# A change to a kernel

A Trainium2 kernel in raw Bass. Each change is traced through the code before it is run; then its result is given, and at the end why.

## The inputs

From the reference program:

~~~python
D_MODEL = 1024
BATCH = 1
SEQ = 512
DEPTH = 2
N_MIXERS = 2
MIX_WIDTH = D_MODEL
X_WIDTH = D_MODEL // 4
N_X_HEADS = 4
X_HEAD_DIM = X_WIDTH // N_X_HEADS
SEQ_MIX_WIDTH = MIX_WIDTH - X_WIDTH
LIN_HEAD_DIM = 128
N_LIN_HEADS = SEQ_MIX_WIDTH // LIN_HEAD_DIM
CONV_WIDTH = 4
CHUNK = 64
SB_HEAD_DIM = 64
N_SB_HEADS = SEQ_MIX_WIDTH // SB_HEAD_DIM
SB_BLOCK = 128
N_MEM = 256
D_FF = 4 * D_MODEL
EPS = 1e-6
N_A_LAYERS = (DEPTH + 1) // 2
N_B_LAYERS = DEPTH // 2
IN_A = 4 * SEQ_MIX_WIDTH + 2 * N_LIN_HEADS + X_WIDTH
IN_B = 3 * SEQ_MIX_WIDTH + X_WIDTH
DEPTH_2 = 1
HG_HEADS = 8
HG_DK = 128
HG_DV = D_MODEL // HG_HEADS
HG_KW = HG_HEADS * HG_DK
HG_VW = HG_HEADS * HG_DV
HG_CHUNK = 32
CONV_WIDTH_2 = D_MODEL
CONV_K = 31
IN_SIZES = (HG_KW, HG_KW, HG_VW, HG_VW, CONV_WIDTH_2, CONV_WIDTH_2, D_MODEL, D_MODEL)
IN_SPLITS = tuple(int(s) for s in np.cumsum(IN_SIZES)[:-1])
N_IN = sum(IN_SIZES)
PEER_HEADS = 8
PEER_NKEYS = 128
PEER_EXPERTS = PEER_NKEYS * PEER_NKEYS
def setup_inputs(seed=0):
    out = dict(first_inputs(seed))
    for name, value in second_inputs(seed + 1).items():
        if name != "x":
            out[name + "_2"] = value
    return out
def setup_inputs(seed=0):
    import zlib
    import numpy as np
    out = dict(_drawn_inputs(seed))
    spreads = {}
    factors = {'mem_norm': 3.521,
     'dt_bias_a': 8.0,
     'ada_b_2': 7.698,
     'norm1_g_2': 8.0,
     'lb_logits_2': 3.765,
     'hg_norm_g_2': 8.0,
     'conv_b_2': 64.0,
     'conv_ln_g_2': 64.0,
     'conv_ln_b_2': 64.0,
     'norm2_g_2': 40.023,
     'final_g_2': 7.812}
    for name, (base, spread) in spreads.items():
        noise = np.random.default_rng([zlib.crc32(name.encode()), seed]).standard_normal(out[name].shape)
        drawn = base * np.exp(spread * noise) if base else spread * noise
        out[name] = jnp.asarray(drawn.astype(out[name].dtype))
    for name, factor in factors.items():
        out[name] = (out[name] * factor).astype(out[name].dtype)
    return out
~~~

## The kernel

This version passes the check below. Parts that the changes do not touch are left out, as marked.

~~~python
from contextlib import ExitStack
import concourse.bass as bass
from concourse import mybir
F32 = mybir.dt.float32
F32R = mybir.dt.float32r
U32 = mybir.dt.uint32
ALU = mybir.AluOpType
ACT = mybir.ActivationFunctionType
AX_X = mybir.AxisListType.X
P = 128
SEQ = 512
D = 1024
DT = D // P
# ... lines 14 to 19 left out
MW = D - XW
# ... lines 21 to 37 left out
RING = 4
UNIT_K = 8
UNIT_N = 256
QUARTERS = 4
# ... lines 42 to 47 stand in the diff
NGRP = NROW // GROUP
BLK_GRP = NE // GROUP
EARLY = 168
LAG = 3
# ... lines 52 to 57 left out
WIDE_FOUR = 48
OUT_SLOTS = 6
# ... lines 60 to 66 left out
class Unit:
    def __init__(self, u, src, cols, slot, load, before):
        self.u, self.src, self.cols = u, src, cols
        self.slot, self.load, self.before = slot, load, before
        self.then, self.split, self.own, self.high, self.space = None, None, None, None, None
def build(nc, a, out):
    ctx = ExitStack()
    with ctx:
# ... lines 75 to 80 left out
        with nc.sbuf_tensor("split_normed", [P, DT, SEQ], F32R) as split_H:
            pass
        H = sb("normed", [P, DT, SEQ])
        with nc.sbuf_tensor("split_branch", [P, DT, SEQ], F32R) as split_Y:
            pass
        Y = sb("branch", [P, DT, SEQ])
        ARENA = 24960
        with nc.sbuf_tensor("split_arena", [P, ARENA], F32R) as split_arena:
# ... lines 89 to 114 left out
        at = 0
        for name, n in VROWS:
            voff[name] = at
            at += n
        VN = at
# ... lines 120 to 123 left out
        landed = [sem(f"weights_landed{i}") for i in range(RING)]
        half_done = sem("half_unit_done")
# ... lines 126 to 137 left out
        units = []
# ... lines 139 to 143 left out
        def unit(src, cols=UNIT_N, slot=None):
            slot = len(units) % RING if slot is None else slot
            held = slot_units[slot]
            u = Unit(len(units), src, cols, slot, len(held) + 1, held[-1] if held else None)
            held.append(u)
            units.append(u)
            return u
        def half_tile(u, half, bank):
            uses[bank] += 1
            return Tile(half_done, 2 * u.u + half + 1, bank, uses[bank])
# ... lines 154 to 165 left out
        def close_ada():
            first = ada_tiles[-1].end if ada_tiles else 0
            t = half_tile(ada_units[-1], 1, 5)
            t.first, t.end = first, 2 * len(ada_units)
            ada_tiles.append(t)
        def column_units(w, first, n, ada=False):
            us = []
            for j in range(n):
                us.append(unit(w[first // UNIT_N + j]))
# ... lines 175 to 195 left out
        memq_tiles = [[half_tile(uses_q, h, h) for h in range(2)]]
        split_halves, own_halves, high_halves = [0], [0], [0]
        def split_units(us, high=False):
            for u in us:
                u.split = split_halves[0]
                split_halves[0] += 2
                if high:
                    u.high = high_halves[0]
                    high_halves[0] += 2
                else:
                    u.own = own_halves[0]
                    own_halves[0] += 2
        IN_OUT, IN_MLP, IN_ATTN = (DT, 4 * DT), (2 * DT, 5 * DT), 3 * DT
        IN_WIDE, IN_MIXED, IN_MERGED = 6 * DT, 7 * DT, 8 * DT
        def plan_mlp(l):
            m = {"norm": aux(4), "first": len(units)}
            up, down = [a[w][4 * QUARTERS * l:4 * QUARTERS * (l + 1)] for w in ("w_up", "w_down")]
            for q in range(QUARTERS):
                uu = [unit(up[4 * q + j]) for j in range(4)]
                ut = [half_tile(u, h, 2 * j + h) for j, u in enumerate(uu) for h in range(2)]
                du = [unit(down[4 * q + j]) for j in range(4)]
# ... lines 217 to 224 stand in the diff
                    m["second"] = uu + du
            m["post"] = aux(4)
            return m
        qkv_units, qkv_tiles = [], []
        cross = [{"sc": [[] for _ in range(XH)], "turn": [[] for _ in range(XH)], "out": []}]
# ... lines 230 to 240 left out
        for i in range(4 * LH):
# ... lines 242 to 249 left out
            for what, x in beside(i):
                if what == "scores":
                    cross[0]["sc"][x] += [aux(4), aux(6)]
                elif what in ("turn0", "turn1"):
                    cross[0]["turn"][x].append(aux(7 if what == "turn0" else 4))
# ... lines 255 to 259 left out
        split_units(qkv_units, True)
# ... lines 261 to 294 left out
        def plan_out(w):
# ... lines 296 to 298 left out
            split_units(u, True)
            post.append(aux(4))
        plan_out(a["w_out"][0:D // UNIT_N])
        mlps = [plan_mlp(0)]
# ... lines 303 to 305 left out
        for first in [3 * MW] + [UNIT_N * j for j in range(3 * MW // UNIT_N)]:
            attn_all.append(unit(a["w_in_b"][first // UNIT_N]))
# ... lines 308 to 310 left out
        ub, sq_units, sv_units = attn_all[0], attn_all[1:1 + 2 * MW // UNIT_N], attn_all[1 + 2 * MW // UNIT_N:]
        memq_units.append([ub])
        memq_tiles.append([half_tile(ub, h, 2 + h) for h in range(2)])
        cross.append({"sc": [[] for _ in range(XH)], "turn": [[] for _ in range(XH)], "out": []})
        sq_tiles = []
        def plan_beside(l, i):
            for what, x in beside(i):
                if what == "scores":
                    cross[l]["sc"][x] += [aux(4), aux(6)]
                elif what in ("turn0", "turn1"):
                    cross[l]["turn"][x].append(aux(7 if what == "turn0" else 4))
                elif what == "out":
                    cross[l]["out"].append(aux(7))
        for j, u in enumerate(sq_units):
            for h in range(2):
                sq_tiles.append(half_tile(u, h, (2 * j + h) % 4))
# ... lines 327 to 334 left out
        attn_units = [ub] + sq_units
        split_units(attn_units[0:ATTN_OWN])
        split_units(attn_units[ATTN_OWN:], True)
# ... lines 338 to 353 left out
        mlps.append(plan_mlp(1))
# ... lines 355 to 358 left out
        for j in range(D // UNIT_N):
            for first, b in ((Z_CA, 0), (Z_CB, 2)):
                u = unit(w2[first // UNIT_N + j])
# ... lines 362 to 370 left out
        split_units(wide_units)
# ... lines 372 to 392 left out
        split_units(ya_units[0:2], True)
        split_units(ya_units[2:] + wo_units)
        wq = a["peer_wq_2"]
        last_norm = [aux(2), aux(3)]
        def query_unit(j, slot):
            return unit(wq[j], slot=slot)
        def held_unit(j, place, load):
            u = Unit(len(units), wq[j], UNIT_N, None, load, None)
            u.space = place
            units.append(u)
            return u
        def same_unit(u):
            v = Unit(len(units), None, u.cols, u.slot, u.load, None)
            v.space = u.space
            units.append(v)
            return v
        def reload_unit(j, slot, before):
            u = query_unit(j, slot)
# ... lines 411 to 422 left out
        first_tiles.append([half_tile(first_units[0], h, h) for h in range(2)])
# ... lines 424 to 436 left out
        def first(u):
# ... lines 438 to 441 left out
        first(reload_unit(5, 0, rest_units[0]))
        rest(2)
        first(reload_unit(6, 1, rest_units[1]))
        first(held_unit(7, 0, 2))
# ... lines 446 to 481 left out
        A_SMALL = (6 * LH + XT) * SEQ
# ... lines 483 to 486 left out
        spare = region(A_SMALL + 2 * SEQ, 8)
        pool512 = [Y[:, i, :] for i in range(8)] + [spare[:, i, :] for i in range(8)]
# ... lines 489 to 498 left out
        gc_tok = tok[:, 1, :].rearrange("p (n h) -> p n h", h=LH)
        bg_tok = tok[:, 2, :].rearrange("p (n h) -> p n h", h=LH)
        kdec_tok = tok[:, 3, :].rearrange("p (h n) -> p h n", n=TT)
        chunk_decay = tok[:, 4, :].rearrange("p (h n) -> p h n", n=TT)
# ... lines 503 to 514 stand in the diff
        MIX_ORDER = list(range(MT, DT)) + list(range(MT))
        mixed_in = each(H)[0:MT] + each(memq_f)
        low_in = each(split_H)[0:MT] + cross_lo
        high_in = [each(split_region(4 * LH * SEQ, DT)), each(split_region(A_SMALL + 2 * SEQ, DT))]
        def column_w(n):
            at = (A_SMALL + 2 * SEQ, A_SMALL + 6 * SEQ, 4 * LH * SEQ + DT * SEQ)[n % 3]
            return split_arena[:, at:at + 1024], split_arena[:, at + 1024:at + 2048]
        def branch_w(n):
            n -= out_units[1][0].split
            hi, lo = ((6 * LH * SEQ - 1024, A_SMALL), (M_HID, M_HID + 1024), (M_HID + 2048, M_HID + 3072))[n % 3]
            return split_arena[:, hi:hi + 1024], split_arena[:, lo:lo + 1024]
        branch_ws = [column_w, branch_w]
# ... lines 527 to 533 stand in the diff
        stick_tmp = Y[:, 0:TT, :]
        attn_last = (arena[:, A_SMALL + 7 * SEQ:A_SMALL + 8 * SEQ], rstd[:, 1, 0:3 * P], sqb[:, 1, 0:2 * P],
                     sqb[:, 1, 2 * P:3 * P])
        attn_of = [[attn_f[:, TT * i + j, j * P:] for j in range(TT)] for i in range(2)] + [attn_last]
        below = [[Y[:, TT + 2 * i + j, :] for j in range(2)] for i in range(2)]
# ... lines 539 to 558 left out
        def wide_w(n):
            n -= wide_units[0].split
            at = F2 + 2048 * (n % 2) if n >= WIDE_FOUR or n % 4 < 2 else A2 + 3 * DT * SEQ + 2048 * (n % 2)
            return split_arena[:, at:at + 1024], split_arena[:, at + 1024:at + 2048]
        y_split = split_Y[:, :, :].rearrange("p a n -> p (a n)")
        def out_w(n):
            n -= ya_units[0].split
            if n == 1:
                at = A2 + 2 * DT * SEQ + 2048
                return split_arena[:, at:at + 1024], split_arena[:, A2 + 2 * SEQ:A2 + 2 * SEQ + 1024]
            slot = n % OUT_SLOTS if n >= OUT_SLOTS else n if n < 2 else 2 + n % 4
            if slot >= 4:
                return y_split[:, 2048 * (n % 2):2048 * (n % 2) + 1024], y_split[:, 2048 * (n % 2) + 1024:2048 * (n % 2 + 1)]
            at = A2 + 2 * DT * SEQ + 2048 * (n % 2) if slot < 2 else F2 + 2048 * (n % 2)
            return split_arena[:, at:at + 1024], split_arena[:, at + 1024:at + 2048]
# ... lines 574 to 637 left out
        split_hi = sem("weight_high_ready")
        split_ready = sem("weight_split_ready")
        high_ready = sem("weight_high_part_ready")
        in_high = sem("input_high_ready")
        in_split = sem("input_split_ready")
# ... lines 643 to 698 left out
        def free(pe, t):
            if t.use > 1:
                pe.wait_ge(bank_out[t.bank], t.use - 1)
# ... lines 702 to 722 left out
        def raw(u):
            return ring[:, u.slot, :].rearrange("p (k n) -> p k n", n=UNIT_N)
# ... lines 725 to 738 left out
        search_end = {k: at + pace * (PIECES - 1) for k, (at, pace) in search_at.items()}
# ... lines 740 to 744 left out
        def _(sp):
            sp.dma_start(mem_f, a["mem"]).then_inc(s_mem, 16)
            def load(u):
                if u.before and u.before.split is not None:
                    sp.wait_ge(split_ready, u.before.split + 2)
                elif u.before:
                    sp.wait_ge(half_done, 2 * (u.before.u + 1))
                sp.dma_start(ring[:, u.slot, 0:u.src.shape[1]], u.src).then_inc(landed[u.slot], 16)
            def load_mlp(l):
                up, down = [a[w][4 * QUARTERS * l:4 * QUARTERS * (l + 1)] for w in ("w_up", "w_down")]
                with sp.Fori(0, QUARTERS) as i:
                    for j, u in enumerate(mlps[l]["units"]):
                        src = up[bass.ds(i * 4 + j, 1)] if j < 4 else down[bass.ds(i * 4 + (j - 4), 1)]
                        sp.wait_ge(half_done, i * 16 + 2 * (u.before.u + 1))
                        sp.dma_start(ring[:, u.slot, :], src.rearrange("o p n -> p (o n)")).then_inc(landed[u.slot], 16)
            load(units[0])
            for i, s_ in enumerate(s_x):
                sp.dma_start(X[:, 4 * i:4 * i + 4, :], a["x"][:, 4 * i:4 * i + 4, :]).then_inc(s_, 16)
            for u in units[1:mlps[0]["first"]]:
                load(u)
            load_mlp(0)
            for u in units[mlps[0]["first"] + 8 * QUARTERS:mlps[1]["first"]]:
                load(u)
            load_mlp(1)
            for u in units[mlps[1]["first"] + 8 * QUARTERS:ya_units[0].u]:
                load(u)
            sp.wait_ge(half_done, 2 * (wide_units[-1].u + 1))
# ... lines 772 to 775 left out
            for h in range(HH):
                sp.wait_ge(h_kd, h + 1)
                sp.dma_start(zga_f[:, h, :], gates_dram[DT + h]).then_inc(zga_back, 16)
                if h % 2:
                    load(ya_units[h // 2])
# ... lines 781 to 783 left out
            for u in wo_units:
                load(u)
            for u in first_units[0:2]:
                load(u)
            sp.wait_ge(half_done, 2 * (wo_units[-1].u + 1))
# ... lines 789 to 793 left out
            for u in first_units[FIRST:PH - 1]:
                load(u)
            sp.wait_ge(half_done, 2 * (rest_units[2].u + 1))
# ... lines 797 to 804 left out
        def _(pool):
# ... lines 806 to 828 left out
            def scale_modulation(u):
                pool.wait_ge(landed[u.slot], 16 * u.load)
                pool.tensor_tensor(raw(u), raw(u), bc_last(c_col[:], UNIT_N), ALU.mult).then_inc(mod_scaled, 1)
            def low_half(u, h, w):
                hi, lo = [x.rearrange("p (k n) -> p k n", n=P) for x in w(u.split + h)]
                pool.wait_ge(high_ready, u.high + h + 1)
                pool.tensor_tensor(lo, raw(u)[:, :, h * P:(h + 1) * P], f32(hi), ALU.subtract).then_inc(split_ready, 1)
            pool.wait_ge(ada_ready, 1)
            for j, u in enumerate(qkv_units):
# ... lines 838 to 840 left out
                for h in range(2):
                    low_half(u, h, column_w)
# ... lines 843 to 854 left out
            def split_half(u, h, w, waits, at):
                part = raw(u)[:, :, h * P:(h + 1) * P]
                hi, lo = [x.rearrange("p (k n) -> p k n", n=P) for x in w(u.split + h)]
                for s_, v in waits:
                    pool.wait_ge(s_, v)
                pool.tensor_tensor(hi, part, bc_mid(ones[:], DT), ALU.mult).then_inc(split_hi, 1)
                pool.wait_ge(split_hi, at)
# ... lines 862 to 891 stand in the diff
                back = QT if i < 4 else i - 3 if i < WIDE_FOUR + 2 else i - 1
                waits = [(landed[u.slot], 16 * u.load), (half_done, 2 * wide_units[0].u + (back if i >= 4 else -back))]
                if i == 3:
                    waits.append((in_split, IN_WIDE + DT))
                split_half(u, h, wide_w, waits, u.own + h + 1)
            pool.wait_ge(half_done, 2 * (wide_units[-1].u + 1))
            for h in range(HH):
# ... lines 899 to 913 left out
                if h == HH - 3:
                    low_half(ya_units[0], 0, out_w)
                elif h == HH - 2:
                    pool.wait_ge(in_split, IN_MIXED + HH - 4)
                    low_half(ya_units[0], 1, out_w)
            pool.wait_ge(h_qd, HH)
            low_half(ya_units[1], 0, out_w)
            pool.wait_ge(in_split, IN_MIXED + HH)
            low_half(ya_units[1], 1, out_w)
            for i, (u, h) in enumerate(((u, h) for u in ya_units[2:] + wo_units for h in range(2)), 4):
                t = hg[HH - 1]["o"]
                place = ((bank_out[t.bank], t.use) if i < OUT_SLOTS else
                         (half_done, 2 * ya_units[0].u + i + 1 - (4 if 8 <= i < 10 else OUT_SLOTS)))
                split_half(u, h, out_w, ((landed[u.slot], 16 * u.load), place), u.own + h + 1)
            for r in range(NROW):
# ... lines 929 to 934 left out
                elif slot_of[r] >= 8:
                    pool.wait_ge(half_done, 2 * (rest_units[rest_order[-1]].u + 1))
# ... lines 937 to 940 left out
        def _(pe):
# ... lines 942 to 966 left out
            def block_of(u, k, c, n=P):
                if u.space is not None:
                    return held_blocks[u.space][k][:, c:c + n]
                return ring[:, u.slot, k * u.cols + c:k * u.cols + c + n]
            def query_landed(u):
                pe.wait_ge(landed[u.slot] if u.space is None else held_landed[u.space], 16 * u.load)
            def project(us, tiles, rhs, width=SEQ, ready=None):
                for j, u in enumerate(us):
                    pe.wait_ge(landed[u.slot], 16 * u.load)
# ... lines 976 to 978 left out
            def product(u, h, t, rhs, width=SEQ, ready=None):
# ... lines 980 to 984 left out
                m.then_inc(half_done, 1)
            def modulation(u):
# ... lines 987 to 989 left out
                c = 2 * u.ada - t.first
# ... lines 991 to 993 left out
                for h in range(2):
                    pe.matmul(psum[t.bank][:, c + h:c + h + 1], mod_part[u.layer][:, u.ada % 2, h * P:(h + 1) * P], ones[:, 0:1],
                              start=True, stop=True).then_inc(half_done, 1)
# ... lines 997 to 999 left out
            def turn(t, parts):
                free(pe, t)
                at = 0
                for src in parts:
                    r, c = src.shape
                    m = pe.transpose(psum[t.bank][0:c, at:at + r], src, ident[0:r, 0:r])
                    at += r
# ... lines 1007 to 1017 left out
            def cross_turn(l, x, mt):
                pe.wait_ge(prob_ready, XH * l + x + 1)
                turn(cross[l]["turn"][x][mt], [prob_of[l][:, n, mt * P:(mt + 1) * P] for n in range(TT)])
            def cross_value(l, x):
# ... lines 1022 to 1024 left out
                for mt in range(2):
                    have(pe, cross[l]["turn"][x][mt])
# ... lines 1027 to 1043 left out
            def split_steps(n, w, t, a_hi, a_lo, k, first, last):
                hi, lo = [x.rearrange("p (k n) -> p k n", n=P)[:, k, :] for x in w(n)]
                pe.matmul(psum[t.bank][:], hi, a_hi[k], start=first, stop=False)
                pe.matmul(psum[t.bank][:], lo, a_hi[k], start=False, stop=False)
                return pe.matmul(psum[t.bank][:], hi, a_lo[k], start=False, stop=last)
            def split_product(u, h, w, t, a_hi, a_lo, ready=None, order=range(DT)):
                for i, k in enumerate(order):
                    if ready:
                        ready(i)
                    m = split_steps(u.split + h, w, t, a_hi, a_lo, k, i == 0, i == DT - 1)
                m.then_inc(half_done, 1)
            def split_first(us, w, tiles, a_hi, a_lo, ready, order=range(DT), part=slice(0, DT)):
                for i, k in list(enumerate(order))[part]:
                    ready(i)
                    for j, t in enumerate(tiles):
                        if t is None:
                            continue
                        if i == 0:
                            pe.wait_ge(split_ready, us[0].split + j + 1)
                            free(pe, t)
                        m = split_steps(us[0].split + j, w, t, a_hi, a_lo, k, i == 0, i == DT - 1)
                        if i == DT - 1:
                            m.then_inc(half_done, 1)
            def split_out(l):
                us, tiles, w = out_units[l], out_tiles[l], branch_ws[l]
                split_first(us, w, tiles[0:2], high_in[l], low_in, lambda i: pe.wait_ge(in_split, IN_OUT[l] + i + 1), MIX_ORDER)
                for j, t in enumerate(tiles):
                    if j >= 2:
                        u, h = us[j // 2], j % 2
                        pe.wait_ge(split_ready, u.split + h + 1)
                        free(pe, t)
                        split_product(u, h, w, t, high_in[l], low_in, None, MIX_ORDER)
# ... lines 1076 to 1108 stand in the diff
            def memory_keys(l, ready=None):
                project([kv_units[l][0]], key_tiles[l], normed_mem, NMEM, ready)
            def memory_values(l, between=None):
                uv = kv_units[l][1]
                pe.wait_ge(landed[uv.slot], 16 * uv.load)
                for n in range(2):
# ... lines 1115 to 1121 left out
                    m.then_inc(half_done, 1)
# ... lines 1123 to 1128 left out
            pe.wait_ge(landed[head_unit.slot], 16 * head_unit.load)
# ... lines 1130 to 1133 left out
            m.then_inc(half_done, 2)
            pre[0] += 1
            project(memq_units[0], memq_tiles[0], normed_x)
# ... lines 1137 to 1142 left out
            for t in memq_tiles[0]:
# ... lines 1144 to 1146 left out
            for i, t in enumerate(qkv_tiles):
# ... lines 1148 to 1151 left out
                pe.wait_ge(split_ready, u.split + i % 2 + 1)
                free(pe, t)
                split_product(u, i % 2, column_w, t, high_in[0], each(split_H),
                              (lambda k: pe.wait_ge(in_split, k + 1)) if i == 0 else None)
                if i % 2:
                    modulation(u.then)
                if i == 1:
                    pe.wait_ge(beta_ready, 1)
                    pe.wait_ge(gates_ready, 1)
                    turn(head_turn, [blk(head_rows[0:HC], n) for n in range(TT)])
# ... lines 1162 to 1168 left out
            for g, d in enumerate(delta):
# ... lines 1170 to 1211 left out
                for j, h in enumerate(heads):
                    turn(d["kturn"][j], [blk(k_f[:, h, :], n) for n in range(TT)])
                    turn(d["vturn"][j], [blk(v_f[:, h, :], n) for n in range(TT)])
# ... lines 1215 to 1257 left out
                            h = g * GH + j
                            m = pe.matmul(blk(psum[t.bank], j), blk(kdec_f[:, h, :], n), blk(v_f[:, h, :], n), start=True,
                                          stop=True)
                        m.then_inc(psum_full, 1)
# ... lines 1262 to 1268 stand in the diff
                free(pe, factor_turn)
                for n in range(TT):
                    m = pe.matmul(psum[factor_turn.bank][:, n:n + 1], blk(rstd[0:1, 0, :], n), ones[0:1, 0:1], start=True,
                                  stop=True)
                m.then_inc(psum_full, 1)
# ... lines 1274 to 1282 stand in the diff
                    token_factors()
                if h:
                    modulation(attn_all[j].then)
                for what, x in beside(i - 1):
                    cross_step(1, what, x)
            pe.wait_ge(norm_out, 3 * DT)
            for j, u in enumerate(sv_units):
                pe.wait_ge(landed[u.slot], 16 * u.load)
                for h in range(2):
# ... lines 1292 to 1297 left out
                    m.then_inc(half_done, 1)
                modulation(attn_all[len(sq_units) + j].then)
                for what, x in beside(len(sq_tiles) + j - 1) if j < 2 else ():
# ... lines 1301 to 1311 left out
            for t in sq_tiles + sv_tiles:
# ... lines 1313 to 1350 left out
            def wide(us, tiles):
                for j, t in enumerate(tiles):
                    u, h = us[j // 2], j % 2
                    pe.wait_ge(split_ready, u.split + h + 1)
                    free(pe, t)
                    split_product(u, h, wide_w, t, each(split_H), each(wide_lo))
            split_first(glu_units, wide_w, glu_tiles[0:2], each(split_H), each(wide_lo), lambda k: pe.wait_ge(in_split, IN_WIDE + k + 1))
# ... lines 1358 to 1399 left out
            for h in range(HH):
                def branch(k):
                    u, t = yb_units[h // 2], yb_tiles[h]
                    if k == 0:
                        pe.wait_ge(landed[u.slot], 16 * u.load)
# ... lines 1405 to 1408 left out
                    if k == DT - 1:
                        m.then_inc(half_done, 1)
# ... lines 1411 to 1432 left out
                turn(hg[h]["kturn"], [blk(h_kdec, n) for n in range(TT)])
                turn(hg[h]["vturn"], [blk(hv_f[:, h, :], n) for n in range(TT)])
            def mixer_first(tiles, part):
                split_first(ya_units, out_w, tiles, each(split_H), each(mixed_lo),
                            lambda k: pe.wait_ge(in_split, IN_MIXED + k + 1), part=part)
# ... lines 1438 to 1446 left out
            for us, tiles, hi, lo in ((ya_units, ya_tiles, split_H, mixed_lo), (wo_units, wo_tiles, merged_hi, merged_lo)):
                hi, lo = each(hi), each(lo)
                if us is wo_units:
                    split_first(us, out_w, tiles[0:2], hi, lo, lambda k: pe.wait_ge(in_split, IN_MERGED + k + 1))
                for j, t in enumerate(tiles):
                    if j >= 2:
                        u, h = us[j // 2], j % 2
                        pe.wait_ge(split_ready, u.split + h + 1)
                        free(pe, t)
                        split_product(u, h, out_w, t, hi, lo)
# ... lines 1457 to 1489 left out
            def query_piece(j, y):
# ... lines 1491 to 1500 left out
                if part:
                    m.then_inc(half_done, 1)
            def first_half(j, h):
# ... lines 1504 to 1509 left out
                m.then_inc(half_done, 1)
            def first_head():
                u = first_units[0]
                pe.wait_ge(landed[u.slot], 16 * u.load)
                for t in first_tiles[0]:
                    free(pe, t)
                for k in range(DT):
                    normed(k)
                    for h, t in enumerate(first_tiles[0]):
                        m = pe.matmul(blk(psum[t.bank], 0), block_of(u, k, h * P), H[:, k, 0:P], start=k == 0, stop=k == DT - 1)
                        if k == DT - 1:
                            m.then_inc(half_done, 1)
            def token_turn(n, x):
                turn(tok_turns[n][x], [blk(H[:, 4 * x + j, :], n) for j in range(4)])
# ... lines 1524 to 1535 left out
            for i in range(NGRP):
# ... lines 1537 to 1553 left out
                if i in x_turn_at:
                    n = x_turn_at[i]
                    for x, t in enumerate(x_turns[n]):
                        turn(t, [blk(X[:, 4 * x + j, :], n) for j in range(4)])
        @block.scalar
        def _(act):
# ... lines 1560 to 1616 left out
            def cross_step(l, what, x):
# ... lines 1618 to 1622 left out
                elif what == "turn0":
                    take(cross[l]["turn"][x][0], prob_t_of[l][:, 0, :])
            def high_half(u, h, w):
                hi, _ = [x.rearrange("p (k n) -> p k n", n=P) for x in w(u.split + h)]
                act.wait_ge(landed[u.slot], 16 * u.load)
                act.activation(hi, raw(u)[:, :, h * P:(h + 1) * P], ACT.Copy).then_inc(high_ready, 1)
            def branch_out(l):
                for k, x in enumerate(out_tiles[l]):
                    full(act, x)
                    act.activation(branch_sq[l][:, k, :], psum[x.bank][:], ACT.Square).then_inc(sq_ready, 1)
                    take(x, Y[:, k, :])
# ... lines 1634 to 1640 stand in the diff
            def cross_high(l):
                for k in range(MT, DT):
                    for x in (2 * (k - MT), 2 * (k - MT) + 1):
                        have(act, cross[l]["out"][x])
                    out_high(l, k)
            def mlp(l):
                m = mlps[l]
                for k in range(DT):
                    residual(act, k)
# ... lines 1650 to 1655 stand in the diff
                        act.wait_ge(bank_out[t.bank], i * 2 + t.use)
                        act.activation(sqb[:, j % 2, :], sqb[:, j % 2, :], ACT.Square).then_inc(hid_square, 1)
                        act.wait_ge(hid_square, i * QT + (FT * l + j + 1))
                        act.activation(hid_hi[:, j, :], sqb[:, j % 2, :], ACT.Copy).then_inc(hid_high, 1)
# ... lines 1660 to 1685 left out
            def column_high(i):
                high_half(qkv_units[i // 2], i % 2, column_w)
# ... lines 1688 to 1707 left out
            for t, dst in zip(memq_tiles[0], (memq_f[:, 0, :], memq_f[:, 1, :])):
# ... lines 1709 to 1777 left out
            high_half(out_units[0][0], 0, column_w)
            high_half(out_units[0][0], 1, column_w)
# ... lines 1780 to 1787 left out
            high_half(out_units[0][1], 0, column_w)
# ... lines 1789 to 1797 left out
            mlp(0)
            upd[0] += 1
            for k in range(DT):
                residual(act, k)
# ... lines 1802 to 1807 stand in the diff
            act.wait_ge(lb_exp, 1)
            act.activation(lb[:], lb[:], ACT.Exp).then_inc(lb_exp, 1)
            attn_halves = [(u, h) for u in attn_units for h in range(2)]
            layer_ada = [u for u in ada_units if u.layer == 1]
# ... lines 1812 to 1818 stand in the diff
                act.wait_ge(landed[u.slot], 16 * u.load)
# ... lines 1820 to 1832 stand in the diff
                for what, x in beside(i):
                    cross_step(1, what, x)
            have(act, factor_turn)
            for i, t in enumerate(sv_tiles):
# ... lines 1837 to 1846 left out
            high_half(out_units[1][0], 0, branch_w)
# ... lines 1848 to 1869 left out
            for h in range(SH):
                if h + 1 < SH:
                    logs(h + 1)
                if h == SH - 1:
                    high_half(out_units[1][0], 1, branch_w)
                    high_half(out_units[1][1], 0, branch_w)
# ... lines 1876 to 1941 left out
            for h in range(HH):
                e = hg[h]
                for lv in range(LEVELS):
# ... lines 1945 to 1950 left out
                    if lv == 5 and HH - 3 <= h < HH - 1:
                        high_half(ya_units[0], h - (HH - 3), out_w)
# ... lines 1953 to 1965 left out
            act.wait_ge(half_done, 2 * (yb_units[-1].u + 1))
            high_half(ya_units[1], 0, out_w)
# ... lines 1968 to 1972 left out
            high_half(ya_units[1], 1, out_w)
# ... lines 1974 to 1978 left out
            first, others = slice(0, P), slice(P, SEQ)
            for k in range(DT):
# ... lines 1981 to 1983 left out
                else:
                    act.wait_ge(block_ready, 1)
                    act.activation(H[:, k, first], X[:, k, first], ACT.Square).then_inc(sq_ready, 1)
# ... lines 1987 to 1992 left out
            def shift(cols, at):
                for k in range(DT):
                    act.wait_ge(scaled_ready, at + k + 1)
                    act.activation(H[:, k, cols], H[:, k, cols], ACT.Identity, bias=ada[:, 3, k:k + 1]).then_inc(norm_out, 1)
            block_factor(last_norm[0], first)
            have(act, wo_tiles[DT - 1])
            act.activation(H[:, DT - 1, others], X[:, DT - 1, others], ACT.Square).then_inc(sq_ready, 1)
            shift(first, 0)
# ... lines 2001 to 2090 left out
        def _(dve):
# ... lines 2092 to 2126 left out
            def mixed_low(l, k):
                at = MIX_ORDER.index(k)
                dve.wait_ge(in_high, IN_OUT[l] + at + 1)
                dve.tensor_tensor(low_in[k], mixed_in[k], f32(high_in[l][k]), ALU.subtract).then_inc(in_split, 1)
            layer_ada_first = next(u for u in ada_units if u.layer == 1)
            def sum_modulation(u):
                if u is layer_ada_first:
                    dve.wait_ge(landed[u.slot], 16 * u.load)
                    dve.tensor_tensor(raw(u), raw(u), bc_last(c_col[:], UNIT_N), ALU.mult).then_inc(mod_scaled, 1)
                dve.wait_ge(mod_scaled, u.ada + 1)
                if u.ada >= 2:
                    dve.wait_ge(half_done, 2 * (ada_units[u.ada - 2].u + 1))
                dve.tensor_reduce(mod_part[u.layer][:, u.ada % 2, :], raw(u).rearrange("p k n -> p n k"), AX_X,
                                  ALU.add).then_inc(mod_sum, 1)
            def keep_modulation(layer):
                t = ada_tiles[layer]
                full(dve, t)
                dve.tensor_tensor(ada[:].rearrange("p a k -> p (a k)")[:, t.first:t.end], psum[t.bank][:, 0:t.end - t.first],
                                  vec[:, voff["ada_b_2"] + t.first:voff["ada_b_2"] + t.end], ALU.add).then_inc(
                    bank_out[t.bank], 1)
            def add_branch_split(post, pre, hi, lo, base, sq=Y):
# ... lines 2148 to 2150 left out
                for k in range(DT + 1):
# ... lines 2152 to 2154 left out
                    if k:
                        dve.wait_ge(in_high, base + k)
                        dve.scalar_tensor_tensor(lo[:, k - 1, :], X[:, k - 1, :], pre(k - 1), f32(hi[:, k - 1, :]), ALU.mult,
                                                 ALU.subtract).then_inc(in_split, 1)
# ... lines 2159 to 2164 left out
            def mlp(l):
                m = mlps[l]
                nrm[0] += 1
                dve.wait_ge(rstd_ready, nrm[0])
                def quarter(i, first, last):
                    for j in range(QT + 1):
                        if j < QT:
                            t = m["up_tiles"][j]
                            dve.wait_ge(t.sem, i * 16 + t.n)
                            if j >= 2:
                                dve.wait_ge(up_ready, i * QT + (FT * l + j - 1))
                            dve.scalar_tensor_tensor(sqb[:, j % 2, :], psum[t.bank][:], 0.0, rstd[:, 0, :], ALU.max,
                                                     ALU.mult).then_inc(bank_out[t.bank], 1)
                        if j:
                            dve.wait_ge(hid_high, i * QT + (FT * l + j))
                            dve.tensor_tensor(hid_lo[:, j - 1, :], sqb[:, (j - 1) % 2, :], f32(hid_hi[:, j - 1, :]),
                                              ALU.subtract).then_inc(up_ready, 1)
                    for k, t in enumerate(m["down_tiles"]):
                        dve.wait_ge(t.sem, i * 16 + t.n)
                        if first:
                            dve.tensor_copy(Y[:, k, :], psum[t.bank][:]).then_inc(bank_out[t.bank], 1)
                        else:
                            dve.tensor_tensor(Y[:, k, :], Y[:, k, :], psum[t.bank][:], ALU.add).then_inc(bank_out[t.bank], 1)
                        if last and 0 < k < DT - 1:
                            add_square(H, k - 1, DT - 3)
                quarter(0, True, False)
                with dve.Fori(1, QUARTERS - 1) as i:
                    quarter(i, False, False)
                quarter(QUARTERS - 1, False, True)
# ... lines 2194 to 2208 left out
            def cross_step(l, what, x):
# ... lines 2210 to 2212 left out
                elif what == "turn1":
                    take(cross[l]["turn"][x][1], prob_t_of[l][:, 1, :])
# ... lines 2215 to 2244 left out
            full(dve, memq_tiles[0][1])
            for k in range(DT):
                dve.wait_ge(in_high, k + 1)
                dve.tensor_tensor(split_H[:, k, :], H[:, k, :], f32(high_in[0][k]), ALU.subtract).then_inc(in_split, 1)
# ... lines 2249 to 2376 left out
            add_branch_split(lambda k: vcol("norm_post_mix", k), lambda k: vcol("norm_pre_mlp", k), in_hi, in_lo, IN_MLP[0])
            mlp(0)
            add_branch_split(lambda k: vcol("norm_post_mlp", k), lambda k: vcol("norm_pre_mix", DT + k), split_Y, attn_lo,
                             IN_ATTN, H)
# ... lines 2381 to 2390 left out
            def take_query(i):
                dst, s = (sq_f[:, i, :], SD ** -0.5) if i < MT else (sk_f[:, i - MT, :], 1.0)
                take_scaled(sq_tiles[i], dst, s)
# ... lines 2394 to 2471 left out
            for k in range(DT + 1):
                if k < DT:
                    if k >= 2:
                        dve.wait_ge(in_split, IN_WIDE + k - 1)
                    dve.scalar_tensor_tensor(sqb[:, k % 2, :], X[:, k, :], mod_gain[:, 0, k:k + 1], rstd[:, 0, :],
                                             ALU.mult, ALU.mult).then_inc(norm_out, 1)
                if k:
                    dve.wait_ge(in_high, IN_WIDE + k)
                    dve.scalar_tensor_tensor(wide_lo[:, k - 1, :], sqb[:, (k - 1) % 2, :], ada[:, 0, k - 1:k],
                                             f32(split_H[:, k - 1, :]), ALU.add, ALU.subtract).then_inc(in_split, 1)
# ... lines 2482 to 2545 left out
            def mixed_rest(h):
                dve.wait_ge(in_high, IN_MIXED + h + 1)
                dve.tensor_tensor(mixed_lo[:, h, :], hq_f[:, h, :], f32(split_H[:, h, :]), ALU.subtract).then_inc(in_split, 1)
# ... lines 2549 to 2612 left out
            for k, t in enumerate(ya_tiles):
# ... lines 2614 to 2616 left out
                if k >= 2:
                    dve.wait_ge(in_split, IN_MERGED + k - 1)
# ... lines 2619 to 2626 left out
            first, others = slice(0, P), slice(P, SEQ)
            for k, t in enumerate(wo_tiles):
                full(dve, t)
                for cols in (slice(0, SEQ),) if k < DT - 1 else (first, others):
                    m = dve.scalar_tensor_tensor(X[:, k, cols], psum[t.bank][:, cols], ada[:, 2, k:k + 1], X[:, k, cols], ALU.mult,
                                                 ALU.add)
                    m.then_inc(block_ready if cols == first else bank_out[t.bank], 1)
# ... lines 2634 to 2785 left out
~~~

## The check

Each version is built for the chip and then run in the instruction-level simulator with its race detector on. The run must end, and the outputs must be finite and agree with the reference within bounds. A version can fail by a data race, a semaphore race, a deadlock, NaN or inf, wrong values, a read of memory that it has not written, or a refusal by the build. The simulator fills memory that was never written with NaN and refuses most reads of bytes that still belong to an earlier tile.

## Change 1, to the kernel above

~~~diff
--- before.py
+++ after.py
@@ -42,6 +42,7 @@
 QT = FF // P // QUARTERS
 HALVES = 4
 ATTN_OWN = 2
+MLP_HIGH = 3
 GROUP = 2
 NE = PH * TOPK
 NROW = TT * NE
@@ -217,8 +218,8 @@
                 dt = [half_tile(u, h, 2 * j + h) for j, u in enumerate(du) for h in range(2)]
                 if q == 0:
                     m["units"], m["up_tiles"], m["down_tiles"] = uu + du, ut, dt
-                    split_units(uu[0:2], True)
-                    split_units(uu[2:] + du)
+                    split_units(uu[0:MLP_HIGH], True)
+                    split_units(uu[MLP_HIGH:] + du)
                 else:
                     split_units(uu + du)
                 if q == 1:
@@ -503,12 +504,23 @@
         soft = sb("softmax_rows", [P, 4, TT])
         def split_region(off, tiles, width=SEQ):
             return split_arena[:, off:off + tiles * width].rearrange("p (t n) -> p t n", n=width)
-        def mlp_w(n):
-            return [split_arena[:, (i * HALVES + n % HALVES) * 1024:(i * HALVES + n % HALVES + 1) * 1024] for i in range(2)]
+        def weight_pair(slot):
+            return [split_arena[:, (i * HALVES + slot) * 1024:(i * HALVES + slot + 1) * 1024] for i in range(2)]
         M_HID = 2 * HALVES * 1024
         hid_hi, hid_lo = [split_region(M_HID + i * QT * SEQ, QT) for i in range(2)]
         in_hi, in_lo = [split_region(M_HID + (2 * QT + i * DT) * SEQ, DT) for i in range(2)]
         branch_sq = [region(M_HID, DT), region(M_HID + DT * SEQ, DT)]
+        SPARE = [(M_HID + (QT - 2) * SEQ, M_HID + (2 * QT - 2) * SEQ), (M_HID + 2 * QT * SEQ, M_HID + (2 * QT + 2) * SEQ)]
+        def shifted_w(first, spare):
+            def w(n):
+                i = n - first
+                if i == HALVES:
+                    return [split_arena[:, at:at + 1024] for at in spare]
+                return weight_pair(i if i < HALVES else (i - 1) % HALVES)
+            return w
+        mlp_w = [shifted_w(m["units"][0].split, SPARE[0]) for m in mlps]
+        def later_w(l):
+            return lambda n: weight_pair((n - mlps[l]["units"][0].split - 1) % HALVES)
         def each(tiles):
             return [tiles[:, k, :] for k in range(tiles.shape[1])]
         cross_lo = each(split_region(6 * LH * SEQ, XT))
@@ -527,7 +539,7 @@
         sq_f = region(M_HID, MT)
         sk_f = region(M_HID + MT * SEQ, MT)
         sv_tok = arena[:, M_HID + 2 * MT * SEQ:M_HID + (2 * MT + LH) * SEQ].rearrange("p (t w) -> p t w", w=MW)
-        attn_w = mlp_w
+        attn_w = shifted_w(attn_units[0].split, SPARE[1])
         attn_lo = in_lo
         soft_f = region(0, 2 * TT)
         attn_f = region(2 * TT * SEQ, 2 * TT)
@@ -862,30 +874,30 @@
                 pool.tensor_tensor(lo, part, f32(hi), ALU.subtract).then_inc(split_ready, 1)
             for l in range(DEPTH):
                 if l:
-                    done = [2 * u.u + h + 1 for u in attn_units for h in range(2)]
                     for i, (u, h) in enumerate((u, h) for u in attn_units for h in range(2)):
-                        place = (half_done, done[i - HALVES] if i >= HALVES else 2 * attn_units[0].u + i + 1 - HALVES)
-                        waits = [(landed[u.slot], 16 * u.load), place]
-                        if i == HALVES - 1:
-                            waits.append((in_split, IN_ATTN + DT))
                         if u.high is None:
-                            split_half(u, h, attn_w, waits, u.own + h + 1)
+                            split_half(u, h, attn_w, ((landed[u.slot], 16 * u.load),
+                                                      (half_done, 2 * attn_units[0].u + i + 1 - HALVES)), u.own + h + 1)
                         else:
+                            if i == HALVES:
+                                pool.wait_ge(in_split, IN_ATTN + DT)
                             low_half(u, h, attn_w)
                 for u in out_units[l]:
                     for h in range(2):
                         low_half(u, h, branch_ws[l])
-                for u in mlps[l]["units"][0:2]:
-                    for h in range(2):
-                        low_half(u, h, mlp_w)
-                for u in mlps[l]["units"][2:]:
-                    for h in range(2):
-                        split_half(u, h, mlp_w, ((landed[u.slot], 16 * u.load), (half_done, 2 * u.u + h + 1 - HALVES)),
+                for i, (u, h) in enumerate((u, h) for u in mlps[l]["units"] for h in range(2)):
+                    if i < 2 * MLP_HIGH:
+                        if i == HALVES:
+                            pool.wait_ge(in_split, IN_MLP[l] + DT)
+                        low_half(u, h, mlp_w[l])
+                    else:
+                        split_half(u, h, mlp_w[l], ((landed[u.slot], 16 * u.load),
+                                                    (half_done, 2 * u.u + h + 1 - (HALVES + 1 if i <= 2 * HALVES else HALVES))),
                                    u.own + h + 1)
                 with pool.Fori(0, QUARTERS - 1) as i:
                     for u in mlps[l]["second"]:
                         for h in range(2):
-                            split_half(u, h, mlp_w, ((landed[u.slot], i * 32 + 16 * u.load),
+                            split_half(u, h, later_w(l), ((landed[u.slot], i * 32 + 16 * u.load),
                                                      (half_done, i * 16 + 2 * u.u + h + 1 - HALVES)),
                                        i * 16 + u.own + h + 1)
             for i, (u, h) in enumerate((u, h) for u in wide_units for h in range(2)):
@@ -1076,33 +1088,33 @@
                 total_sum(post[l], branch_sq[l])
             def mlp(l):
                 m = mlps[l]
-                split_first(m["units"], mlp_w, m["up_tiles"][0:3], each(in_hi), each(in_lo),
+                split_first(m["units"], mlp_w[l], m["up_tiles"][0:HALVES], each(in_hi), each(in_lo),
                             lambda k: pe.wait_ge(in_split, IN_MLP[l] + k + 1))
                 total_sum(m["norm"], Y)
-                def quarter(i, first):
+                def quarter(i, first, w):
                     def begin(u, h, t):
                         pe.wait_ge(split_ready, i * 16 + u.split + h + 1)
                         pe.wait_ge(bank_out[t.bank], i * 2 + (t.use - 1))
                     for n in range(first, 8):
                         u, h, t = m["units"][n // 2], n % 2, m["up_tiles"][n]
                         begin(u, h, t)
-                        split_product(u, h, mlp_w, t, each(in_hi), each(in_lo))
+                        split_product(u, h, w, t, each(in_hi), each(in_lo))
                     u = m["units"][4]
                     for k in range(DT):
                         pe.wait_ge(up_ready, i * QT + (FT * l + k + 1))
                         for h, t in enumerate(m["down_tiles"][0:2]):
                             if k == 0:
                                 begin(u, h, t)
-                            x = split_steps(u.split + h, mlp_w, t, each(hid_hi), each(hid_lo), k, k == 0, k == DT - 1)
+                            x = split_steps(u.split + h, w, t, each(hid_hi), each(hid_lo), k, k == 0, k == DT - 1)
                             if k == DT - 1:
                                 x.then_inc(half_done, 1)
                     for n in range(2, 8):
                         u, h, t = m["units"][4 + n // 2], n % 2, m["down_tiles"][n]
                         begin(u, h, t)
-                        split_product(u, h, mlp_w, t, each(hid_hi), each(hid_lo))
-                quarter(0, 3)
+                        split_product(u, h, w, t, each(hid_hi), each(hid_lo))
+                quarter(0, HALVES, mlp_w[l])
                 with pe.Fori(1, QUARTERS) as i:
-                    quarter(i, 0)
+                    quarter(i, 0, later_w(l))
                 total_sum(m["post"], H, 2)
             normed_x = [H[:, k, :] for k in range(DT)]
             normed_mem = [mem_n[:, k, :] for k in range(DT)]
@@ -1262,7 +1274,7 @@
             head_sums(o_sums, 2 * LH)
             split_out(0)
             mlp(0)
-            split_first([ub], attn_w, memq_tiles[1] + sq_tiles[0:1], each(split_Y), each(attn_lo),
+            split_first([ub], attn_w, memq_tiles[1] + sq_tiles[0:2], each(split_Y), each(attn_lo),
                         lambda k: pe.wait_ge(in_split, IN_ATTN + k + 1))
             total_sum(norms[2], H)
             def token_factors():
@@ -1274,9 +1286,10 @@
             for i, t in enumerate(sq_tiles[1:], 1):
                 j, h = divmod(i, 2)
                 u = sq_units[j]
-                pe.wait_ge(split_ready, u.split + h + 1)
-                free(pe, t)
-                split_product(u, h, attn_w, t, each(split_Y), each(attn_lo))
+                if i > 1:
+                    pe.wait_ge(split_ready, u.split + h + 1)
+                    free(pe, t)
+                    split_product(u, h, attn_w, t, each(split_Y), each(attn_lo))
                 if i == 1:
                     for t in memq_tiles[1]:
                         have(pe, t)
@@ -1634,7 +1647,7 @@
                     if k + 3 < DT:
                         high_half(out_units[l][(k + 3) // 2], (k + 3) % 2, branch_ws[l])
                     for n in {DT - 4: (0,), DT - 3: (1,), DT - 2: (2, 3)}.get(k, ()):
-                        high_half(mlps[l]["units"][n // 2], n % 2, mlp_w)
+                        high_half(mlps[l]["units"][n // 2], n % 2, mlp_w[l])
                 norm_factor(post[l])
             def out_high(l, k):
                 act.activation(high_in[l][k], mixed_in[k], ACT.Copy).then_inc(in_high, 1)
@@ -1650,6 +1663,11 @@
                     act.activation(in_hi[:, k, :], X[:, k, :], ACT.Identity, scale=vcol("norm_pre_mlp", DT * l + k)).then_inc(
                         in_high, 1)
                     act.activation(Y[:, k, :], X[:, k, :], ACT.Square).then_inc(sq_ready, 1)
+                    if k == DT // 2:
+                        act.wait_ge(in_split, IN_MLP[l] + 1)
+                        high_half(m["units"][2], 0, mlp_w[l])
+                act.wait_ge(half_done, 2 * m["units"][0].u + 1)
+                high_half(m["units"][2], 1, mlp_w[l])
                 norm_factor(m["norm"])
                 with act.Fori(0, QUARTERS) as i:
                     for j, t in enumerate(m["up_tiles"]):
@@ -1802,6 +1820,9 @@
                 act.activation(split_Y[:, k, :], X[:, k, :], ACT.Identity, scale=vcol("norm_pre_mix", DT + k)).then_inc(
                     in_high, 1)
                 act.activation(H[:, k, :], X[:, k, :], ACT.Square).then_inc(sq_ready, 1)
+                if k == DT // 2:
+                    act.wait_ge(half_done, 2 * attn_units[0].u)
+                    high_half(attn_units[ATTN_OWN], 0, attn_w)
             norm_factor(norms[2])
             for k in range(DT):
                 act.activation(H[:, k, :], X[:, k, :], ACT.Identity, scale=vcol("norm_pre_mix", DT + k)).then_inc(norm_out, 1)
@@ -1812,7 +1833,7 @@
             def attn_high(i):
                 if i < len(attn_halves):
                     u, h = attn_halves[i]
-                    v, g = attn_halves[i - HALVES]
+                    v, g = attn_halves[i - (HALVES + 1 if i <= 2 * HALVES else HALVES)]
                     act.wait_ge(half_done, 2 * v.u + g + 1)
                     high_half(u, h, attn_w)
             def scale_modulation(u):
@@ -1820,13 +1841,13 @@
                 for k in range(DT):
                     m = act.activation(raw(u)[:, k, :], raw(u)[:, k, :], ACT.Copy, scale=c_col[:, k:k + 1])
                 m.then_inc(mod_scaled, 1)
-            for i in range(2 * ATTN_OWN, HALVES + 1):
-                attn_high(i)
+            attn_high(HALVES + 1)
             full(act, factor_turn)
             act.activation(rstd_tok[:], psum[factor_turn.bank][:, 0:TT], ACT.Copy).then_inc(bank_out[factor_turn.bank], 1)
             ada_at = 1
             for i in range(len(sq_tiles)):
-                attn_high(HALVES + 1 + i)
+                if i:
+                    attn_high(HALVES + 1 + i)
                 while layer_ada[ada_at].u < attn_all[1 + (i + 1) // 2].u + 2:
                     scale_modulation(layer_ada[ada_at])
                     ada_at += 1
~~~

### Trace

1. Hunks in order.
   - MLP_HIGH = 3: six up halves per MLP get their high part from ScalarE instead of four.
   - `mlp_w` becomes per-layer `shifted_w`: halves 0..3 use slots 0..3, half 4 a SPARE pair, later ones slot (i-1)%4. `later_w` gives (n-first-1)%4.
   - `attn_w` becomes `shifted_w` with SPARE[1].
   - Pool: attention waits, the `in_split` delays and the MLP waits on `half_done` change.
   - PE: `split_first` over four tiles in the MLPs and in attention; `quarter` takes `w`.
   - ACT: half 4 (and 5) high parts move into the residual loops; `attn_high` offsets change.

2. Layout, in fp32 columns. QT = 4096/128/4 = 8. Slot s is hi at 1024s and lo at 4096+1024s. M_HID = 8192, hid_hi is 8192..12287, hid_lo 12288..16383, in_hi 16384..20479, in_lo 20480..24575. SPARE[0] is 11264 and 15360, which are tiles 6 and 7 of hid_hi and hid_lo. SPARE[1] is 16384 and 17408, tiles 0..3 of in_hi. All lie below ARENA = 24960.

3. Does SPARE[0] collide with a live tile in quarter 0? hid_hi[6] is written by ACT after `bank_out` of up tile 6, which DVE raises only after half 6 completes. The Trainium skill's TensorE page says matmuls complete in program order, so half 4 has been read by then. Earlier contents, where they are the branch squares, are consumed by the post norm before `residual(act, k)` can pass. No collision.

4. Quarter 0 reuse. Half 5 uses slot 0, and ACT waits `half_done` 2u+1, so half 0 is done. Half 6 on Pool waits for count 7-5 = 2, so half 1 is done (slot 1). Half 7 waits 3 (slot 2), half 8 waits 4 (slot 3). Half 9 uses slot 0, last held by half 5, and waits 10-4 = 6, so half 5 is done. Half 15 uses slot 2, last held by 11, and waits 12. Each is exact.

5. Quarter hand-over. PE in quarters 1..3 uses `later_w(l)` with quarter-0 split numbers m = 0..15: slots 3,0,1,2,... Pool uses `m["second"]`, with split numbers 16 higher: half 16 gives 15%4 = 3. Both agree, since 16 is a multiple of 4. Half 16 waits for count 13, and slot 3 was last held by half 12. This closes.

6. Counters. High numbering per MLP is halves 0..5; ACT issues 0..3 in `branch_out`, then 4 and 5 in `mlp(l)`, the same order that Pool's `u.high + h + 1` expects. Own counts ten in quarter 0, sixteen afterwards, matching `i * 16 + u.own`.

7. Could the MLP start deadlock? PE needs `split_ready` for halves 0..3, whose high parts precede the residual loop. Pool's delay at i == 4 waits `IN_MLP[l] + DT`, which comes from DVE and ACT. ACT's half 4 waits for one `in_split`, also without PE. Its half 5 waits for half 0's product, which needs all eight `in_high`, issued earlier in ACT's queue. No cycle. Banks 0..3 hold the four tiles, and `m["norm"]` is in bank 4.

8. Hand-over from mlp(0) to attention. Let B be `half_done` before mlp(0). The MLP has 64 halves. PE issues `mlp(0)` and then `split_first([ub], ...)` directly. Tile thresholds are 2*u+half+1 on a running count, so 2*attn_units[0].u = B+64. The planning lines 303 to 305 are left out, but no PE product stands between the two calls.

9. Which slots do the last halves of mlp(0) use? In the last trip m = 12, 13, 14, 15 gives (m-1)%4 = 3, 0, 1, 2. So half 60 reads slot 3, half 61 slot 0, half 62 slot 1 and half 63 slot 2. Attention half 0 uses `weight_pair(0)`, columns 0..1023 and 4096..5119, the very columns half 61 reads.

10. What holds Pool before it writes them? For i = 0 it runs `split_half(u, h, attn_w, ((landed...), (half_done, 2 * attn_units[0].u + i + 1 - HALVES)), ...)`. The value is B+64-3 = B+61, meaning halves 0..60 are done. Half 61 is the 62nd, so B+62 is needed. i = 1 waits B+62 but writes slot 1, read by half 62, which completes at B+63. i = 2 waits B+63 but writes slot 2, read by half 63, which completes at B+64. i = 3 waits B+64 and writes slot 3, last read by half 60. The old `n % HALVES` ran on through both phases, so half 60+i was the previous holder and the same formula was exact. The new attention map restarts at 0 while the MLP map ends rotated by one.

11. Does another wait cover the gap? Pool's preceding instruction is the split of half 63, which waits for count B+60. `landed` of `ub`: SP's load waits only for `split_ready` of the slot's previous unit. By the ring of four with no unit between, that unit is mlp unit 28, halves 56 and 57, and Pool splits these well before half 61 is multiplied. So a landed `ub` does not imply half 61 is done. The removed `in_split` wait was only at i == 3 in the old code, never at 0..2. No line makes Pool wait for half 61: its write of `hi` and PE's reads as stationary operand are unordered. In time they meet as well: half 60's completion releases Pool just as half 61's 24 matmuls begin, if `ub` has landed.

12. Remaining attention items. SPARE[1] hi is written after `half_done` B+64, so in_hi has no PE reader left. sv_tok ends at 17408 and overlaps 16384..17407, but sv products follow sq tile 2 on PE and their copies follow those. Where the layer-1 cross buffers lie is partly left out. ACT offsets: half 5 waits half 0, 6 waits 1, 7 waits 2, 8 waits 3, 9 waits 5, all matching their slots. Skipping i = 0 avoids issuing half 5 twice. Banks 2, 3, 0, 1 for the four first tiles are distinct. SP's load of sq unit 1 needs at most early Pool splits; the placement of the interleaved units is left out.

13. Weighing. The MLP-internal rotation and the attention-internal offsets hold. The boundary does not: three Pool writes are each released one half too early over slots that PE still reads. The missing order holds on every schedule, so the race detector is expected to report Pool's write of slot 0 against the matmuls of down half 61 of mlp(0), before any wrong value is compared. The forecast is a data race.

Verdict before the run: it fails with a data race (chance of passing: 4 in 100).

### Result

The version failed with a data race.

~~~text
RaceCondition: Single-core race (core 0)
WRITE(split_arena) without proper synchronization with prior op READ(split_arena) which is PE instruction #3103, but this WRITE is only synchronized with PE instructions through #3100.
Prior Instruction I-6852 :  PE Matmult out=[dt.float32@bank5_set:[[512, 128], [1, 512]]] in=[dt.float32r@split_arena_set+12288:[[24960, 128], [1, 512]], dt.float32r@split_arena_set:[[24960, 128], [1, 128]]] start_tensor_calc=False stop_tensor_calc=False tile_size=(128, 128) tile_position=(0, 0) 
Current Instruction I-928 :  PL TensorTensor wait:S[half_unit_done]>=133 out=[dt.float32r@split_arena_set:[[24960, 128], [1, 1024]]] in=[dt.float32@weight_ring_set:[[8192, 128], [256, 8], [1, 128]], dt.float32@ones_set:[[128, 128], [0, 8], [1, 128]]] op=AluOpType.mult  update:S[weight_high_ready]++1
~~~

## Trying a fix

Step 10 found this fault. `S[half_unit_done]>=133` is B+61 with B+64 = 136; the Pool write at column 0 is attention half 0, and PE #3103 is a read in half 61. The repair can raise the first three thresholds by one, without requiring attention products.

~~~diff
--- before.py
+++ after.py
@@ -878,5 +878,5 @@
                         if u.high is None:
                             split_half(u, h, attn_w, ((landed[u.slot], 16 * u.load),
-                                                      (half_done, 2 * attn_units[0].u + i + 1 - HALVES)), u.own + h + 1)
+                                                      (half_done, 2 * attn_units[0].u + min(0, i + 2 - HALVES))), u.own + h + 1)
                         else:
                             if i == HALVES:
~~~

Halves 0 to 3 now wait for 134, 135, 136 and 136, so the last readers of slots 0, 1 and 2 are done, and slot 3 keeps its sufficient wait. The `min` stops half 3 from waiting for an attention product that itself needs half 3. No column moves. The remaining risk is a second fault in the spare pair, whose later neighbours are partly left out. Chance of passing: 83 in 100.

The patched version failed with a data race.

~~~text
RaceCondition: Single-core race (core 0)
WRITE(arena) without proper synchronization with prior op READ(split_arena) which is PE instruction #3285, but this WRITE is only synchronized with PE instructions through #3281.
Prior Instruction I-7080 :  PE Matmult out=[dt.float32@bank2_set:[[512, 128], [1, 512]]] in=[dt.float32r@split_branch_set:[[4096, 128], [1, 512]], dt.float32r@split_arena_set+17408:[[24960, 128], [1, 128]]] start_tensor_calc=False stop_tensor_calc=False tile_size=(128, 128) tile_position=(0, 0) 
Current Instruction I-14578 : ACT Activation wait:S[score_max_ready]>=9 out=[dt.float32@arena_set+17408:[[24960, 128], [1, 256]], dt.float32@softmax_rows_set+4:[[16, 128], [1, 1]]] in=[dt.float32@bank4_set:[[512, 128], [1, 256]], dt.float32@softmax_rows_set:[[16, 128], [1, 1]], 1, 0] func=ActivationFunctionType.Exp 
~~~

### A second try, on top of the first

The first fault is gone; a second one that it hid now shows. PE #3285 reads columns 17408..17535 as stationary operand into bank 2. `SPARE[1]` puts half 4's low part at 8192 + 18*512 = 17408, and half 4 is query tile 2, bank (2*1 + 0) % 4 = 2. ACT's `Exp`, waiting for `score_max_ready` 9, writes 17408..17663: likely a layer-1 cross buffer, placed just past `sv_tok`, which ends at 17408. PE runs cross steps between query tiles, so scores can release ACT before half 4 is multiplied. The low part needs columns idle until then. Columns 15360..16383 lie in `sv_tok`, whose products follow every query product, and in `hid_lo`, whose MLP readers are done at count 136. The high part, 16384..17407, also lies in `sv_tok` and can stay.

~~~diff
--- before.py
+++ after.py
@@ -511,5 +511,5 @@
         in_hi, in_lo = [split_region(M_HID + (2 * QT + i * DT) * SEQ, DT) for i in range(2)]
         branch_sq = [region(M_HID, DT), region(M_HID + DT * SEQ, DT)]
-        SPARE = [(M_HID + (QT - 2) * SEQ, M_HID + (2 * QT - 2) * SEQ), (M_HID + 2 * QT * SEQ, M_HID + (2 * QT + 2) * SEQ)]
+        SPARE = [(M_HID + (QT - 2) * SEQ, M_HID + (2 * QT - 2) * SEQ), (M_HID + 2 * QT * SEQ, M_HID + (2 * QT - 2) * SEQ)]
         def shifted_w(first, spare):
             def w(n):
~~~

Half 4's pair becomes 16384..17407 and 15360..16383, clear of the columns from 17408 on. ACT writes the high part only after count 136, and Pool the low part after `high_ready`, so no reader of `hid_lo` is left. The copies into `sv_tok` follow PE's later value products. No count or space total changes. A left-out use of these columns early in attention, or another hidden fault, is the remaining risk. Chance of passing: 85 in 100.

The patched version passed the check.

The run passes, so both reported races are gone; the first edit was run alone and met the second race, the second edit was never run without the first, and the patched version was not run on a chip. The patch cures both faults. Pool's first three attention writes each wait for one more MLP half, the one that last reads the slot. Letting the attention slots continue the MLP's order is another place to mend the first fault. That the `Exp` output is a layer-1 cross buffer was a guess at left-out lines, marked as likely. The printed lines do not show every use of columns 15360..16383 early in attention either; for those the second try rests on the passing run.

## Why change 1 failed

The deciding rule comes from code and message: a slot's write must wait for its last reader, and a count proves that only if it is at least the count at which that reader finishes. In the kernel before the change, the same wait was exact because `mlp_w` and `attn_w` were one `n % HALVES` map.

The second fault falls under a rule of space: a borrowed pair must not share columns with a buffer whose next write is not ordered after the pair's last product. Before the change attention borrowed nothing: all attention weights that go through `attn_w` stood in the four slots, columns 0..8191.

A chip is exposed too. Nothing orders the two accesses of either race, and the Trainium skill's overview calls unsynchronised concurrent access to the same memory a real hazard. Wrong weights there are possible; not run.

The trace in hindsight. The forecast was right, and steps 9 and 10 decided it. The trace named no second fault. Step 12 left open where the layer-1 cross buffers lie, and there the second race probably stood: the low columns of `SPARE[1]` were written by ACT while PE could still read them. Step 13 weighed only the offsets and the boundary.

Step 1 is false where it says "half 4 (and 5) high parts move into the residual loops". Only half 4 is inside; in the MLP half 5 follows the loop, and in attention it is issued by `attn_high(HALVES + 1)` after it.

Step 3's claim about the branch squares rests on left-out lines. Step 8's doubt about lines 303 to 305 is settled: the first message's 133 makes `attn_units[0].u` 68, and #3103, in bank 5 and part of the product that raises the count to 134, is half 61, so halves 62 and 63 end at 135 and 136 and no unit stands between mlp(0) and `ub`.

To carry over. When a change rotates the slot map of a weight ring used in successive phases, list the slots of the last halves of one phase, one for each slot, against those of the first halves of the next, and compare each writer's wait with the count at which that slot's last reader finishes. For a borrowed pair, also list every buffer that shares its columns and may still be in use when the pair is written, or may be written before the pair's last product.
